# A change to a kernel

A Trainium2 kernel in Tile for eight cores. Each change is traced through the code before it is run; then its result is given, and at the end why.

## The inputs

From the reference program:

~~~python
D_MODEL = 1024
BATCH = 1
SEQ = 512
DEPTH = 1
GRID_W = 64
CTX_LEN = 256
D_MIX = D_MODEL
D_REC = D_MIX // 2
D_ATT = D_MIX - D_REC
HEAD_DIM = 64
N_ATT_HEADS = D_ATT // HEAD_DIM
N_REC_BLOCKS = 8
REC_BLOCK = D_REC // N_REC_BLOCKS
CONV_W = 4
CONV_PAD_LEFT = 2
LRU_C = 8.0
WIN_ROWS = 8
WIN_COLS = 16
D_FF = 2816
N_MOD = 9
RES_W_FFN = 0.5
EPS = 1e-6
NEG_INF = -1e30
C_RG = D_REC
C_Q = 2 * D_REC
C_K = C_Q + D_ATT
C_V = C_K + D_ATT
D_IN = C_V + D_ATT
kernel_name = "hybrid_rglru_natten_macaron_dit_layer"
_drawn_inputs = setup_float32
def setup_float32(seed: int = 0) -> dict:
    key = jax.random.key(0)
    ks = jax.random.split(key, 24)
    nrm = jax.random.normal
    f32 = jnp.float32
    lam_u = jax.random.uniform(ks[20], (DEPTH, 2, D_REC), f32, 0.9, 0.999)
    a0 = lam_u ** (1.0 / LRU_C)
    return {
        "x": nrm(ks[0], (BATCH, SEQ, D_MODEL), f32),
        "c": nrm(ks[1], (BATCH, D_MODEL), f32),
        "ctx": nrm(ks[2], (BATCH, CTX_LEN, D_MODEL), f32),
        "c_ctx": nrm(ks[3], (D_MODEL,), f32),
        "w_mod": nrm(ks[4], (DEPTH, D_MODEL, N_MOD * D_MODEL), f32) * D_MODEL ** -0.5,
        "b_mod": nrm(ks[5], (DEPTH, N_MOD * D_MODEL), f32) * 0.02,
        "norm_pre": 1.0 + 0.05 * nrm(ks[6], (DEPTH, 3, D_MODEL), f32),
        "norm_post": 1.0 + 0.05 * nrm(ks[7], (DEPTH, 3, D_MODEL), f32),
        "ffn1_w_gu": nrm(ks[8], (DEPTH, D_MODEL, 2 * D_FF), f32) * D_MODEL ** -0.5,
        "ffn1_w_down": nrm(ks[9], (DEPTH, D_FF, D_MODEL), f32) * D_FF ** -0.5,
        "ffn2_w_gu": nrm(ks[10], (DEPTH, D_MODEL, 2 * D_FF), f32) * D_MODEL ** -0.5,
        "ffn2_w_down": nrm(ks[11], (DEPTH, D_FF, D_MODEL), f32) * D_FF ** -0.5,
        "w_in": nrm(ks[12], (DEPTH, D_MODEL, D_IN), f32) * D_MODEL ** -0.5,
        "w_out": nrm(ks[13], (DEPTH, D_MIX, D_MODEL), f32) * D_MIX ** -0.5,
        "conv_w": nrm(ks[14], (DEPTH, CONV_W, D_REC), f32) * CONV_W ** -0.5,
        "conv_b": nrm(ks[15], (DEPTH, D_REC), f32) * 0.02,
        "lru_wa": nrm(ks[16], (DEPTH, 2, N_REC_BLOCKS, REC_BLOCK, REC_BLOCK), f32) * REC_BLOCK ** -0.5,
        "lru_ba": nrm(ks[17], (DEPTH, 2, D_REC), f32) * 0.02,
        "lru_wx": nrm(ks[18], (DEPTH, 2, N_REC_BLOCKS, REC_BLOCK, REC_BLOCK), f32) * REC_BLOCK ** -0.5,
        "lru_bx": nrm(ks[19], (DEPTH, 2, D_REC), f32) * 0.02,
        "lru_lambda": jnp.log(a0) - jnp.log1p(-a0),
        "na_rpb": nrm(ks[21], (DEPTH, N_ATT_HEADS, 2 * WIN_ROWS - 1, 2 * WIN_COLS - 1), f32) * 0.1,
    }
def setup_float32(seed=0):
    import zlib
    import numpy as np
    out = dict(_drawn_inputs(seed))
    spreads = {}
    factors = {'conv_b': 3.67, 'lru_ba': 49.223, 'lru_bx': 8.0, 'na_rpb': 50.909}
    for name, (base, spread) in spreads.items():
        noise = np.random.default_rng([zlib.crc32(name.encode()), seed]).standard_normal(out[name].shape)
        drawn = base * np.exp(spread * noise) if base else spread * noise
        out[name] = __import__('jax').numpy.asarray(drawn.astype(out[name].dtype))
    for name, factor in factors.items():
        out[name] = (out[name] * factor).astype(out[name].dtype)
    return out
def setup_inputs():
    return {k: jnp.asarray(v).astype(jnp.bfloat16) for k, v in setup_float32(0).items()}
~~~

## The kernel

This version passes the check below.

~~~python
import numpy as np
import concourse.bass as bass
from concourse import mybir
BF = mybir.dt.bfloat16
F32 = mybir.dt.float32
AF = mybir.ActivationFunctionType
OP = mybir.AluOpType
AX = mybir.AxisListType
GROUPS = [list(range(8))]
ALL = ("core_a", "core_b", "hbm")
DFF = 352
EPS = 1e-6
def input_shard_spec():
    return {
        "x": (None, ALL, None),
        "ctx": (None, ALL, None),
        "ffn1_w_down": (None, ALL, None),
        "ffn2_w_down": (None, ALL, None),
        "conv_w": (None, None, ALL),
        "conv_b": (None, ALL),
        "lru_wa": (None, None, ALL, None, None),
        "lru_wx": (None, None, ALL, None, None),
        "lru_ba": (None, None, ALL),
        "lru_bx": (None, None, ALL),
        "lru_lambda": (None, None, ALL),
        "na_rpb": (None, ALL, None, None),
    }
def _consts():
    import ml_dtypes
    bf = ml_dtypes.bfloat16
    eye = np.eye(128, dtype=bf)
    anti = np.ascontiguousarray(np.eye(128)[::-1]).astype(bf)
    masks = np.zeros((128, 3, 8, 32), np.float32)
    for p in range(128):
        c = 15 - (p % 16)
        for b, lo in enumerate((max(c, 8), c, min(c, 8))):
            m = np.full(32, -1e30, np.float32)
            m[lo : lo + 16] = 0.0
            masks[p, b] = m
    return eye, anti, masks.astype(bf).reshape(128, 768)
def kernel(tc, ins, outs):
    nc = tc.nc
    T, V, S, G, SP = nc.tensor, nc.vector, nc.scalar, nc.gpsimd, nc.sync
    out = outs[0]
    pid = SP.partition_id()
    eye_np, anti_np, masks_np = _consts()
    eye_d = nc.inline_tensor(eye_np, name="eye_const")
    anti_d = nc.inline_tensor(anti_np, name="anti_const")
    mask_d = nc.inline_tensor(masks_np, name="mask_const")
    from contextlib import ExitStack
    es = ExitStack()
    with es:
        ET = mybir.EngineType
        es.enter_context(tc.manual_schedule(engines={ET.PE, ET.Activation, ET.DVE, ET.SP}))
        sb = es.enter_context(tc.sbuf_pool(name="sb", bufs=1))
        wk = es.enter_context(tc.sbuf_pool(name="wk", bufs=2))
        pf = es.enter_context(tc.psum_pool(name="pf", bufs=6))
        pt = es.enter_context(tc.psum_pool(name="pt", bufs=2))
        dr = es.enter_context(tc.tile_pool(name="dr", bufs=1, space=bass.MemoryType.DRAM))
        def st(shape, dt, name, tag=None):
            return sb.tile(shape, dt, name=name, tag=tag or name)
        SYNC = mybir.DependencyInfo(mybir.DependencyClass.Sync, mybir.DependencyReason.DATA)
        def table(name):
            S.preload_act_table_set(name)
        LNEXP = "natural_log_exp_and_others"
        TANH = "exp_and_others"
        SILU = "silu_and_others"
        xo = st([96, 1024], BF, "xo")
        eye = st([128, 128], BF, "eye")
        ct = st([128, 2, 8], BF, "ct")
        SP.dma_start(out=xo[0:64, :], in_=ins["x"][0])
        S.dma_start(out=eye[:], in_=eye_d[:, :])
        S.dma_start(out=xo[64:96, :], in_=ins["ctx"][0])
        S.dma_start(out=ct[:, 0, :], in_=ins["c"].rearrange("o (p k) -> (o p) k", k=8))
        S.dma_start(out=ct[:, 1, :], in_=ins["c_ctx"].rearrange("(p k) -> p k", k=8))
        wm = ins["w_mod"][0].rearrange("(p k) c -> p k c", k=8)
        wm1 = st([128, 8, 256], BF, "wm1")
        SP.dma_start(out=wm1[:], in_=wm[:, :, bass.ds(pid * 256, 256)])
        vec = st([120, 128], BF, "vec")
        SP.dma_start(out=vec[0:72, :], in_=ins["b_mod"].rearrange("o (t p) -> (o t) p", p=128))
        SP.dma_start(out=vec[72:96, :], in_=ins["norm_pre"].rearrange("o i (k p) -> (o i k) p", p=128))
        SP.dma_start(out=vec[96:120, :], in_=ins["norm_post"].rearrange("o i (k p) -> (o i k) p", p=128))
        gu, dn = [], []
        for f in (1, 2):
            gu.append(st([128, 8, 2 * DFF], BF, f"gu{f}"))
            dn.append(st([128, 3, 1024], BF, f"dn{f}"))
        def load_gu(i):
            src = ins[f"ffn{i+1}_w_gu"][0].rearrange("(k p) c -> p k c", p=128)
            return [
                SP.dma_start(
                    out=gu[i][:, k0 : k0 + 4, h * DFF : (h + 1) * DFF],
                    in_=src[:, k0 : k0 + 4, bass.ds(pid * DFF + h * 2816, DFF)],
                )
                for h in range(2)
                for k0 in (0, 4)
            ]
        def load_dn(i):
            src = ins[f"ffn{i+1}_w_down"][0]
            return [
                SP.dma_start(out=dn[i][:, 0:2, :], in_=src[0:256, :].rearrange("(k p) d -> p k d", p=128)),
                SP.dma_start(out=dn[i][0:96, 2, :], in_=src[256:352, :]),
            ]
        gate_loads = load_gu(0)
        ones = st([128, 128], BF, "ones")
        V.memset(ones[:], 1.0 / 1024)
        epst = st([128, 1], F32, "epst")
        V.memset(epst[:], EPS)
        tiny = st([128, 1], F32, "tiny")
        V.memset(tiny[:], 1e-18)
        wm2 = st([128, 8, 1024], BF, "wm2", "wm2")
        win = st([128, 8, 320], BF, "win")
        prm = st([128, 8], BF, "prm")
        wab = st([128, 2, 128], BF, "wab")
        V.memset(wab[:], 0.0)
        anti = st([128, 128], BF, "anti")
        msk = st([128, 3, 256], BF, "msk")
        zz = st([1, 64], BF, "zz")
        V.memset(zz[:], 0.0)
        bias = st([128, 8, 32], BF, "bias")
        wout = st([128, 8, 1024], BF, "wout")
        r1 = dr.tile([1, 512], BF, name="r1")
        r2 = dr.tile([1, 15 * 16 * 32], BF, name="r2")
        r1a, r2a = r1[:], r2[:]
        def load_vectors():
            with nc.allow_non_contiguous_dma(reason="tiny per-channel vectors"):
                for j, nme in enumerate(("lru_ba", "lru_bx", "lru_lambda")):
                    S.dma_start(out=prm[:, j : j + 1], in_=ins[nme].rearrange("o d (c u) -> (o d c) u", u=1))
                for d in range(2):
                    S.dma_start(out=prm[d * 64 : d * 64 + 64, 3:4], in_=ins["conv_b"].rearrange("o (c u) -> (o c) u", u=1))
                S.dma_start(out=prm[0:64, 4:8], in_=ins["conv_w"][0].rearrange("k c -> c k"))
        def load_bias(step):
            if step == 0:
                SP.dma_start(out=r1[0:1, 0:8], in_=zz[0:1, 0:8])
                SP.dma_start(out=r1[0:1, 473:512], in_=zz[0:1, 0:39])
                SP.dma_start(out=r1[0:1, 8:473], in_=ins["na_rpb"].rearrange("o h a b -> o (h a b)"))
            elif step == 1:
                SP.dma_start(
                    out=r2a.rearrange("o (a c j) -> (o a) c j", a=15, c=16),
                    in_=bass.AP(r1a.tensor, r1a.offset, [[31, 15], [1, 16], [1, 32]]),
                )
            else:
                SP.dma_start(out=bias[:], in_=bass.AP(r2a.tensor, r2a.offset, [[32, 128], [512, 8], [1, 32]]))
        def load_mixer():
            load_bias(2)
            SP.dma_start(out=anti[:], in_=anti_d[:, :])
            SP.dma_start(out=msk[:], in_=mask_d[:, :].rearrange("p (b j) -> p b j", b=3))
            for j, nme in enumerate(("lru_wa", "lru_wx")):
                for d in range(2):
                    SP.dma_start(out=wab[d * 64 : d * 64 + 64, j, d * 64 : d * 64 + 64], in_=ins[nme][0, d, 0])
            wi = ins["w_in"][0].rearrange("(k p) c -> p k c", p=128)
            for o, g in enumerate((1, 0, 3, 2, 4)):
                SP.dma_start(out=win[:, :, o * 64 : (o + 1) * 64], in_=wi[:, :, bass.ds(pid * 64 + g * 512, 64)])
        load_bias(0)
        def bck(a, n):
            return a.unsqueeze(2).to_broadcast([128, 8, n])
        def bct(a, n):
            return a.unsqueeze(1).to_broadcast([128, 8, n])
        def sumsq(parts, n):
            ps = pt.tile([128, n], F32, name="prms", tag="ptr")
            k = 0
            for y in parts:
                kk = y.shape[1]
                sq = wk.tile([128, kk, n], BF, name=f"sq{kk}_{n}", bufs=4)
                S.activation(sq[:], y, AF.Square)
                yield
                for j in range(kk):
                    T.matmul(ps[:], lhsT=ones[:], rhs=sq[:, j, :], start=(k == 0), stop=(k == 7))
                    k += 1
            return ps
        def rstd(ps, n):
            l = wk.tile([128, n], F32, name=f"ln{n}", bufs=3)
            S.activation(l[:], ps[:], AF.Ln, bias=epst[:])
            yield
            r = wk.tile([128, n], F32, name=f"rs{n}", bufs=3)
            S.activation(r[:], l[:], AF.Exp, scale=-0.5)
            yield
            return r
        def scaled(parts, g, n):
            z = wk.tile([128, 8, n], F32, name=f"pz{n}", bufs=3)
            k = 0
            for y in parts:
                kk = y.shape[1]
                V.tensor_tensor(z[:, k : k + kk, :], y, g[:, k : k + kk].unsqueeze(2).to_broadcast([128, kk, n]), op=OP.mult)
                k += kk
            return z
        def prenorm(x, n, gs, h):
            gg, sh = gs
            gen = sumsq([x], n)
            next(gen)
            z = scaled([x], gg, n)
            ps = yield from rest(gen)
            yield
            r = yield from rstd(ps, n)
            V.tensor_tensor(z[:], z[:], bct(r[:], n), op=OP.mult)
            yield
            V.tensor_tensor(h, z[:], bck(sh[:], n), op=OP.add)
            yield
        def rest(gen):
            return (yield from gen)
        def postnorm(parts, x, n, g, o):
            gen = sumsq(parts, n)
            for _ in parts:
                next(gen)
            ps = yield from rest(gen)
            yield
            z = scaled(parts, g, n)
            r = yield from rstd(ps, n)
            V.tensor_tensor(z[:], z[:], bct(r[:], n), op=OP.mult)
            yield
            V.tensor_tensor(o, z[:], x, op=OP.add)
            yield
        def run(*tasks):
            todo = [[s, g] for s, g in tasks]
            step = 0
            while todo:
                for t in list(todo):
                    if t[0] <= step:
                        try:
                            next(t[1])
                        except StopIteration:
                            todo.remove(t)
                step += 1
        def mod_tiles(w, n, name):
            ps = pf.tile([128, n, 2], F32, name="pmod", tag="f")
            for t in range(n):
                for k in range(8):
                    T.matmul(ps[:, t, :], lhsT=w[:, k, t * 128 : (t + 1) * 128], rhs=sc[:, :, k],
                             start=(k == 0), stop=(k == 7))
            mine = st([128, 2 * n], F32, name + "m")
            V.tensor_copy(mine[:], ps[:].rearrange("p t v -> p (t v)"))
            return mine
        def mvec(m, v):
            if m < 2:
                return e1[:].rearrange("p r (i v) -> p (r i) v", v=2)[:, m * 8 : m * 8 + 8, v]
            return e2[:].rearrange("p r (i v) -> p (r i) v", v=2)[:, m * 8 - 16 : m * 8 - 8, v]
        def shift_scale(i, v):
            sh = st([128, 8], F32, f"sh{i}{v}")
            V.tensor_tensor(sh[:], mvec(3 * i, v), vecT[:, 24 * i : 24 * i + 8], op=OP.add)
            sl = st([128, 8], F32, f"sl{i}{v}")
            V.tensor_tensor(sl[:], mvec(3 * i + 1, v), vecT[:, 24 * i + 8 : 24 * i + 16], op=OP.add)
            gg = st([128, 8], F32, f"gg{i}{v}")
            V.scalar_tensor_tensor(gg[:], sl[:], 1.0, vecT[:, 72 + 8 * i : 80 + 8 * i], op0=OP.add, op1=OP.mult)
            return gg, sh
        def gate_vec(i, v, rw):
            a = st([128, 8], F32, f"ga{i}{v}")
            V.tensor_tensor(a[:], mvec(3 * i + 2, v), vecT[:, 24 * i + 16 : 24 * i + 24], op=OP.add)
            g = st([128, 8], F32, f"gt{i}{v}")
            V.scalar_tensor_tensor(g[:], a[:], rw, vecT[:, 96 + 8 * i : 104 + 8 * i], op0=OP.mult, op1=OP.mult)
            return g
        def collective(outs_, n):
            return tc.collective(replica_groups=GROUPS, shared_outs=outs_, sems=n)
        def send(cc, i, dst, src, repeat=None, rearrange=None):
            kw = {"repeat": repeat} if repeat else {"rearrange": rearrange}
            inc = cc.remote_dma_broadcast_einops(dst, src, remote_sem=cc.sems[i], **kw)
            cc.wait_inc(cc.sems[i], inc, acquire=[dst])
            return cc.last_trigger.ins
        AGF = "R p f -> S p R f"
        AGK = "R p k t -> S p R k t"
        A2A = "R p S f -> S p R f"
        CH = (("c", slice(64, 96), 1), ("a", slice(0, 32), 0), ("b", slice(32, 64), 0))
        MT = [(0, 128), (128, 128), (256, 96)]
        def half(nm):
            return slice(0, 32) if nm == "a" else slice(32, 64)
        def hdst(nm, h_c, h_l):
            return h_c[:] if nm == "c" else h_l[:, :, :, half(nm)]
        def hview(nm, k, h_c, h_l):
            return h_c[:, :, k, :] if nm == "c" else h_l[:, :, k, half(nm)]
        def gate_up(i, rhs, n, act):
            for m, (o, w) in enumerate(MT):
                ps = pf.tile([128, 2, n], F32, name="pgu", tag="f")
                for h in range(2):
                    for k in range(8):
                        T.matmul(ps[0:w, h, :], lhsT=gu[i][:, k, h * DFF + o : h * DFF + o + w], rhs=rhs(k),
                                 start=(k == 0), stop=(k == 7))
                sg = wk.tile([128, n], BF, name=f"sg{n}")
                S.activation(sg[0:w, :], ps[0:w, 0, :], AF.Silu)
                V.tensor_tensor(act[0:w, m, :], ps[0:w, 1, :], sg[0:w, :], op=OP.mult)
                yield
        def down(i, act, part):
            for f in range(0, 8, 2):
                ps = pf.tile([128, 2, 256], F32, name="pdn", tag="f")
                for j in range(2):
                    for m, (o, w) in enumerate(MT):
                        T.matmul(ps[:, j, :], lhsT=dn[i][0:w, m, (f + j) * 128 : (f + j + 1) * 128],
                                 rhs=act[0:w, m, :], start=(m == 0), stop=(m == 2))
                src = ps[:].rearrange("p j (s t) -> p s j t", s=8)
                if (f // 2) % 2 == 0:
                    V.tensor_copy(part[:, :, f : f + 2, :], src)
                else:
                    S.activation(part[:, :, f : f + 2, :], src, AF.Copy)
                yield
        def down_send(cc, slot, i, act, dst):
            part = wk.tile([128, 8, 8, 32], BF, name="part")
            yield from down(i, act, part)
            send(cc, slot, dst, part[:].rearrange("p s k t -> p s (k t)"), rearrange=A2A)
        def add_parts(rv):
            parts = []
            for q in range(2):
                ps = pf.tile([128, 4, 32], F32, name="prd", tag="f")
                for r in range(8):
                    T.matmul(ps[:].rearrange("p k t -> p (k t)"), lhsT=eye[:], rhs=rv[:, r, q * 128 : q * 128 + 128],
                             start=(r == 0), stop=(r == 7))
                parts.append(ps[:])
            return parts
        table(LNEXP)
        ce = st([128, 16], F32, "ce")
        ctf = ct[:].rearrange("p v k -> p (v k)")
        S.activation(ce[:], ctf, AF.Exp, scale=-1.0)
        V.tensor_scalar(ce[:], ce[:], 1.0, None, op0=OP.add)
        V.reciprocal(ce[:], ce[:])
        sc = st([128, 2, 8], BF, "sc")
        V.tensor_tensor(sc[:].rearrange("p v k -> p (v k)"), ctf, ce[:], op=OP.mult)
        x0 = st([128, 8, 96], F32, "x0")
        e1 = st([128, 8, 4], F32, "mod1e")
        e2 = st([128, 8, 14], F32, "mod2e")
        hc = st([128, 8, 8, 32], BF, "hc")
        hl = st([128, 8, 8, 64], BF, "hl", "hl")
        acts = {nm: st([128, 3, 256], BF, f"act{nm}") for nm in "cab"}
        with collective([e1[:], e2[:], hc[:], hl[:]], 5) as cc:
            for q in range(2):
                px = pt.tile([128, 4, 96], BF, name="ptr")
                for k in range(4):
                    T.transpose(px[:, k, :], xo[:, (4 * q + k) * 128 : (4 * q + k + 1) * 128], eye[0:96, 0:96])
                V.tensor_copy(x0[:, 4 * q : 4 * q + 4, :], px[:])
            m1 = mod_tiles(wm1, 2, "mod1")
            trig = send(cc, 0, e1[:], m1[:], AGF)
            for ld in gate_loads[2:]:
                tc.add_manual_dep(ld.ins, trig.name, SYNC, reason="after the first gather")
            xh = st([128, 8, 96], F32, "xh", "xh")
            hpre = {}
            def first_norm():
                ps = yield from sumsq([x0[:, 0:4, :], x0[:, 4:8, :]], 96)
                r0 = yield from rstd(ps, 96)
                hpre["r"] = r0
            run((0, first_norm()))
            table(SILU)
            load_vectors()
            pv = pt.tile([128, 120], BF, name="ptr")
            T.transpose(pv[:], vec[:], eye[0:120, 0:120])
            vecT = st([128, 120], F32, "vecT")
            V.tensor_copy(vecT[:], pv[:])
            for i, (nm, sl, v) in enumerate(CH):
                V.tensor_tensor(xh[:, :, sl], x0[:, :, sl], bct(hpre["r"][:, sl], 32), op=OP.mult)
                if i != 2:
                    gs0 = shift_scale(0, v)
                t = wk.tile([128, 8, 32], F32, name="pn32")
                V.tensor_tensor(t[:], xh[:, :, sl], bck(gs0[0][:], 32), op=OP.mult)
                h = st([128, 8, 32], BF, f"h0own{nm}")
                V.tensor_tensor(h[:], t[:], bck(gs0[1][:], 32), op=OP.add)
                trig = send(cc, i + 1, hdst(nm, hc, hl), h[:], AGK)
            first = load_dn(0)[0]
            tc.add_manual_dep(first.ins, trig.name, SYNC, reason="after the first gathers")
            load_bias(1)
            SP.dma_start(out=wm2[:, :, 0:896], in_=wm[:, :, bass.ds(pid * 896 + 2048, 896)])
            load_mixer()
            for nm, sl, v in CH[0:2]:
                for _ in gate_up(0, lambda k: hview(nm, k, hc, hl), 256, acts[nm]):
                    pass
            prf = st([128, 8], F32, "prf")
            V.tensor_copy(prf[:, 0:4], prm[:, 0:4])
            V.tensor_copy(prf[0:64, 4:8], prm[0:64, 4:8])
            hb = st([128, 2], F32, "hb")
            V.tensor_scalar(hb[:], prf[:, 0:2], 0.5, None, op0=OP.mult)
            diag = st([64, 4, 128], BF, "diag")
            for j in range(4):
                for d in range(2):
                    V.tensor_scalar(diag[:, j, d * 64 : d * 64 + 64], eye[0:64, 0:64], prf[0:64, 4 + j : 5 + j], None, op0=OP.mult)
            bm = st([128, 3, 4, 8, 16], BF, "bm")
            bsum = st([128, 3, 8, 32], BF, "bsum")
            for b in range(3):
                G.tensor_tensor(bsum[:, b, :, :], bias[:], msk[:, b, :].rearrange("p (r j) -> p r j", j=32), op=OP.add)
            G.memset(bm[:, :, 0:2], -1e30)
            G.memset(bm[:, :, 2:4], 0.0)
            G.tensor_copy(bm[:, 0, 0, :, 0:8], bsum[:, 0, :, 8:16])
            G.tensor_copy(bm[:, 0, 1, :, :], bsum[:, 0, :, 16:32])
            G.tensor_copy(bm[:, 1, 0, :, :], bsum[:, 1, :, 0:16])
            G.tensor_copy(bm[:, 1, 1, :, :], bsum[:, 1, :, 16:32])
            G.tensor_copy(bm[:, 2, 0, :, :], bsum[:, 2, :, 0:16])
            G.tensor_copy(bm[:, 2, 1, :, 8:16], bsum[:, 2, :, 16:24])
            m2 = mod_tiles(wm2, 7, "mod2")
            send(cc, 4, e2[:], m2[:], AGF)
            gub = gate_up(0, lambda k: hview("b", k, hc, hl), 256, acts["b"])
            next(gub)
            gv0 = {v: gate_vec(0, v, 0.5) for v in (1, 0)}
            gs1 = {v: shift_scale(1, v) for v in (1, 0)}
            for _ in gub:
                pass
        h1c = st([128, 8, 8, 32], BF, "h1c", "hc")
        h1l = st([128, 8, 8, 64], BF, "h1l")
        rv = {nm: st([128, 8, 256], BF, f"rv{nm}") for nm in "cab"}
        x1 = {"c": st([128, 8, 32], F32, "x1c")}
        x1l = st([128, 8, 64], F32, "x1l")
        x1["a"], x1["b"] = x1l[:, :, 0:32], x1l[:, :, 32:64]
        x1["c"] = x1["c"][:]
        xpc = st([64, 259], BF, "xpc")
        xpl = st([64, 515], BF, "xpl")
        for t_, n in ((xpc, 256), (xpl, 512)):
            V.memset(t_[:, 0:2], 0.0)
            V.memset(t_[:, n + 2 : n + 3], 0.0)
        gr = st([64, 512], F32, "gr")
        qT = st([64, 4, 8, 16], BF, "qT")
        kc = st([64, 256], BF, "kc")
        kT = st([64, 8, 64], BF, "kT")
        VG = [[(0, 0, 8), (8, 56, 8)], [(0, 8, 16)], [(0, 24, 16)], [(0, 40, 16)]]
        kt = [kT[:].rearrange("p r (g c) -> p r g c", c=8)[:, :, 0::7, :]] + [kT[:, :, 8 + 16 * g : 24 + 16 * g] for g in range(3)]
        vt = [st([64, 8, 16], BF, f"vt{g}") for g in range(4)]
        vtc = st([64, 256], BF, "vtc")
        vl = st([128, 4, 64], BF, "vl")
        vc = st([128, 2, 64], BF, "vc")
        def v_tokens(dst, src):
            pvv = pt.tile([128, 64], BF, name="pvv", tag="ptr")
            T.transpose(pvv[:], src, eye[0:64, 0:64])
            V.tensor_copy(dst, pvv[:])
        def project(nm, psl, o, w):
            for k in range(8):
                T.matmul(psl, lhsT=win[:, k, o : o + w], rhs=hview(nm, k, h1c, h1l), start=(k == 0), stop=(k == 7))
        def nat(ap, c0):
            return ap.rearrange("p (r c) -> p r c", c=64)[:, :, c0 : c0 + 32]
        xl = st([128, 768], BF, "xl")
        ta = st([128, 768], F32, "ta", "xh")
        tx = st([128, 768], F32, "tx")
        av = st([128, 768], F32, "av")
        th = st([128, 768], F32, "th")
        q1 = st([128, 768], F32, "q1")
        uu = st([128, 768], F32, "uu")
        hcs = st([128, 256], F32, "hcs")
        hf = st([128, 256], F32, "hf")
        hs = st([128, 512], BF, "hs")
        SEG = [slice(0, 256), slice(256, 512), slice(512, 768)]
        pj = {}
        def grid(t_, lo):
            return t_[lo : lo + 64, :].rearrange("p (r c) -> p r c", c=32)
        def proj(nm, o, w):
            pj[nm, o] = pf.tile([w, 256], F32, name="pin", tag="f")
            project(nm, pj[nm, o][:], o, w)
            return pj[nm, o]
        def out_v(nm):
            c0 = 0 if nm == "a" else 32
            p2 = grid(pj[nm, 256], 0)
            for g, pieces in enumerate(VG):
                for o, g0, w in pieces:
                    lo, hi = max(g0, c0), min(g0 + w, c0 + 32)
                    if lo < hi:
                        V.tensor_copy(vt[g][:, :, o + lo - g0 : o + hi - g0], p2[:, :, lo - c0 : hi - c0])
        def out_x(nm):
            c0 = 0 if nm == "a" else 32
            V.tensor_copy(nat(xpl[:, 2:514], c0), grid(pj[nm, 0], 64))
        def out_g(nm):
            c0 = 0 if nm == "a" else 32
            S.activation(nat(gr[:], c0), grid(pj[nm, 0], 0), AF.Copy)
            gelu_poly(c0)
        def out_k(nm):
            c0 = 0 if nm == "a" else 32
            V.tensor_copy(kT[:, :, c0 : c0 + 32], grid(pj[nm, 128], 0))
        def out_q(nm):
            c0 = 0 if nm == "a" else 32
            for b in range(2):
                S.activation(qT[:, c0 // 16 + b, :, :], grid(pj[nm, 128], 64)[:, :, 16 * b : 16 * b + 16], AF.Copy, scale=0.125)
        g1 = st([64, 512], F32, "g1")
        def gelu_poly(c0):
            o, i = nat(g1[:], c0), nat(gr[:], c0)
            G.tensor_tensor(o, i, i, op=OP.mult)
            G.tensor_scalar(o, o, 0.044715, 1.0, op0=OP.mult, op1=OP.add)
            G.tensor_tensor(o, o, i, op=OP.mult)
        def conv_mm(src, t0):
            ps = pf.tile([128, 256], F32, name="pcv", tag="f")
            for j in range(4):
                T.matmul(ps[:], lhsT=diag[:, j, :], rhs=src[:, t0 + j : t0 + j + 256], start=(j == 0), stop=(j == 3))
            return ps
        def conv_f(ps, seg):
            V.tensor_scalar(xl[0:64, seg], ps[0:64, :], prf[0:64, 3:4], None, op0=OP.add)
        def conv_b(ps, seg):
            S.activation(xl[64:128, seg], ps[64:128, ::-1], AF.Identity, bias=prf[64:128, 3:4])
        def gate_tanh(tt):
            for j, dst in ((0, ta), (1, tx)):
                ps = pf.tile([128, 256], F32, name="pcv", tag="f")
                T.matmul(ps[:], lhsT=wab[:, j, :], rhs=xl[:, tt], start=True, stop=True)
                S.activation(dst[:, tt], ps[:], AF.Tanh, bias=hb[:, j : j + 1], scale=0.5)
        def gate_decay(tt):
            S.activation(av[:, tt], ta[:, tt], AF.Exp, bias=lam[:, 2:3], scale=lam[:, 2:3])
            S.activation(th[:, tt], ta[:, tt], AF.Tanh, bias=lam[:, 1:2], scale=lam[:, 1:2])
            G.tensor_tensor(q1[:, tt], av[:, tt], av[:, tt], op=OP.mult)
        def gate_q(tt):
            V.scalar_tensor_tensor(q1[:, tt], q1[:, tt], 1.0, th[:, tt], op0=OP.add, op1=OP.mult)
        def gate_u(tt):
            V.scalar_tensor_tensor(uu[:, tt], tx[:, tt], 1.0, xl[:, tt], op0=OP.add, op1=OP.mult)
        def drive_act(tt):
            S.activation(q1[:, tt], q1[:, tt], AF.Ln, bias=tiny[:], scale=0.25)
            S.activation(q1[:, tt], q1[:, tt], AF.Exp, scale=0.5)
        def drive_mul(tt):
            V.tensor_tensor(uu[:, tt], uu[:, tt], q1[:, tt], op=OP.mult)
        GRP = ((0, 1), (1, 2), (2, 3), (3, 0))
        pss, pes, sms = {}, {}, {}
        def score_bias(b):
            kind = (0, 1, 1, 2)[b]
            pss[b] = pf.tile([128, 512], F32, name="pss", tag="f")
            T.matmul(pss[b][:], lhsT=anti[:], rhs=bm[:, kind].rearrange("p i r c -> p (i r c)"), start=True, stop=False)
        def scores(b):
            ps = pss[b]
            qb = qT[:, b, :, :].rearrange("p r c -> p (r c)")
            for i, g in enumerate(GRP[b]):
                T.matmul(ps[:, 128 * i : 128 * i + 128], lhsT=qb, rhs=kt[g], start=False, stop=False)
            T.matmul(ps[:, 256:512], lhsT=qb, rhs=kc[:], start=False, stop=True)
        def row_max(b):
            mx = wk.tile([128, 1], F32, name="mx", bufs=4)
            V.tensor_reduce(mx[:], pss[b][:], axis=AX.X, op=OP.max, negate=True)
            sms[b] = mx
        def expo(b):
            pe = wk.tile([128, 512], BF, name="pe", bufs=4)
            sm = wk.tile([128, 1], F32, name="sm", bufs=4)
            S.activation(pe[:], pss[b][:], AF.Exp, bias=sms[b][:], accum_out=sm[:])
            pes[b] = (pe, sm)
        def normalise(b):
            pe, sm = pes[b]
            V.reciprocal(sm[:], sm[:])
            V.tensor_scalar(pe[:], pe[:], sm[:], None, op0=OP.mult)
        ptts, pos = {}, {}
        def flip(b):
            ptts[b] = pt.tile([128, 4, 128], BF, name="ptr")
            for i in range(4):
                T.transpose(ptts[b][:, i, :], pes[b][0][:, i * 128 : i * 128 + 128], eye[:])
        def flip_out(b):
            pT = wk.tile([128, 4, 128], BF, name="pT")
            V.tensor_copy(pT[:], ptts[b][:])
            ptts[b] = pT
        def values(b):
            vals = [vl[:, GRP[b][0], :], vl[:, GRP[b][1], :], vc[:, 0, :], vc[:, 1, :]]
            po = pf.tile([128, 128], F32, name="po", tag="f")
            for i in range(4):
                T.matmul(po[64:128, :], lhsT=vals[i], rhs=ptts[b][:, i, :], start=(i == 0), stop=(i == 3))
            S.activation(ycat[64:128, :].rearrange("p (r c) -> p r c", c=64)[:, :, 16 * b : 16 * b + 16],
                         po[64:128, :].rearrange("p (r c) -> p r c", c=16), AF.Copy)
        ycat = st([128, 512], BF, "ycat")
        lam = st([128, 4], F32, "lam")
        lt = st([128, 2], F32, "lt")
        def lam_params():
            S.activation(lt[:, 0:1], prf[:, 2:3], AF.Abs)
            S.activation(lt[:, 0:1], lt[:, 0:1], AF.Exp, scale=-1.0)
            S.activation(lt[:, 0:1], lt[:, 0:1], AF.Ln, bias=1.0)
            V.tensor_scalar(lt[:, 1:2], prf[:, 2:3], -1.0, 0.0, op0=OP.mult, op1=OP.max)
            V.tensor_tensor(lam[:, 0:1], lt[:, 0:1], lt[:, 1:2], op=OP.add)
            V.tensor_scalar(lam[:, 1:2], lam[:, 0:1], 4.0, None, op0=OP.mult)
            V.tensor_scalar(lam[:, 2:3], lam[:, 0:1], -4.0, None, op0=OP.mult)
        with collective([t_[:] for t_ in rv.values()] + [h1c[:], h1l[:]], 6) as cc:
            def chain(i, nm, sl, v):
                parts = add_parts(rv[nm])
                yield from postnorm(parts, x0[:, :, sl], 32, gv0[v], x1[nm])
                h = st([128, 8, 32], BF, f"h1own{nm}")
                yield from prenorm(x1[nm], 32, gs1[v], h[:])
                trigs.append(send(cc, 3 + i, hdst(nm, h1c, h1l), h[:], AGK))
            trigs = []
            run(*[(4 * i, down_send(cc, i, 0, acts[nm], rv[nm][:])) for i, (nm, _, _) in enumerate(CH)])
            table(LNEXP)
            lam_params()
            run(*[((0, 2, 5)[i], chain(i, *ch)) for i, ch in enumerate(CH)])
            trig = trigs[-1]
        gv1 = gate_vec(1, 0, 1.0)
        gs2 = shift_scale(2, 0)
        gv2 = gate_vec(2, 0, 0.5)
        first = load_gu(1)[0]
        tc.add_manual_dep(first.ins, trig.name, SYNC, reason="after the second gathers")
        load_dn(1)
        SP.dma_start(out=wout[0:64, :, :], in_=ins["w_out"][0, 0:512, :].rearrange("(k p) d -> p k d", p=64))
        SP.dma_start(out=wout[64:128, :, :], in_=ins["w_out"][0, 512:1024, :].rearrange("(k p) d -> p k d", p=64))
        table(TANH)
        s0, s1, s2 = SEG
        pc = proj("c", 64, 128)
        V.tensor_copy(xpc[:, 2:258], pc[0:64, :])
        S.activation(kc[:], pc[64:128, :], AF.Copy)
        proj("a", 0, 128)
        out_x("a")
        out_g("a")
        proj("a", 128, 128)
        out_q("a")
        out_k("a")
        p_ = conv_mm(xpc, 0)
        conv_f(p_, s0)
        conv_b(p_, s0)
        proj("b", 0, 128)
        out_x("b")
        gate_tanh(s0)
        proj("b", 128, 128)
        out_g("b")
        out_k("b")
        p0 = conv_mm(xpl, 0)
        p1 = conv_mm(xpl, 256)
        conv_f(p0, s1)
        conv_b(p1, s1)
        conv_f(p1, s2)
        conv_b(p0, s2)
        out_q("b")
        pc2 = proj("c", 256, 64)
        S.activation(vtc[:], pc2[:], AF.Copy)
        proj("a", 256, 64)
        gate_tanh(s1)
        out_v("a")
        proj("b", 256, 64)
        gate_tanh(s2)
        for b in range(4):
            score_bias(b)
            scores(b)
        row_max(0)
        gate_decay(s0)
        gate_decay(s1)
        out_v("b")
        row_max(1)
        gate_u(s0)
        gate_q(s0)
        gate_u(s1)
        gate_q(s1)
        gate_decay(s2)
        row_max(2)
        gate_u(s2)
        expo(0)
        gate_q(s2)
        row_max(3)
        expo(1)
        S.activation(g1[:], g1[:], AF.Tanh, scale=0.7978845608028654)
        table(LNEXP)
        for t_ in range(2):
            v_tokens(vc[:, t_, :], vtc[:, t_ * 128 : t_ * 128 + 128])
        for g in range(4):
            v_tokens(vl[:, g, :], vt[g][:].rearrange("p r c -> p (r c)"))
        normalise(0)
        flip(0)
        drive_act(s0)
        drive_act(s1)
        normalise(1)
        flip(1)
        drive_act(s2)
        drive_mul(s0)
        V.tensor_tensor_scan(hcs[:], av[:, s0], uu[:, s0], 0.0, op0=OP.mult, op1=OP.add)
        drive_mul(s1)
        V.tensor_tensor_scan(hf[:], av[:, s1], uu[:, s1], hcs[:, 255:256], op0=OP.mult, op1=OP.add)
        drive_mul(s2)
        V.tensor_tensor_scan(hs[:, 256:512], av[:, s2], uu[:, s2], hf[:, 255:256], op0=OP.mult, op1=OP.add)
        flip_out(0)
        expo(2)
        flip_out(1)
        expo(3)
        values(0)
        S.activation(hs[:, 0:256], hf[:], AF.Copy)
        values(1)
        normalise(2)
        flip(2)
        flip_out(2)
        normalise(3)
        flip(3)
        flip_out(3)
        values(2)
        G.tensor_scalar(g1[:], g1[:], 1.0, 0.5, op0=OP.add, op1=OP.mult)
        G.tensor_tensor(g1[:], g1[:], gr[:], op=OP.mult)
        values(3)
        py = pf.tile([64, 512], F32, name="py", tag="f")
        T.matmul(py[:], lhsT=eye[:, 0:64], rhs=hs[:], start=True, stop=False)
        T.matmul(py[:], lhsT=eye[:, 64:128], rhs=hs[:, ::-1], start=False, stop=True)
        V.tensor_tensor(ycat[0:64, :], g1[:], py[:], op=OP.mult)
        yr = st([128, 8, 64], BF, "yr")
        h2l = st([128, 8, 8, 64], BF, "h2l", "hl")
        rv2 = {nm: st([128, 8, 256], BF, f"rv2{nm}", f"rv{nm}") for nm in "ab"}
        fa = st([64, 8, 1024], BF, "fa", "wm2")
        x2 = st([128, 8, 64], F32, "x2")
        x3 = st([128, 8, 64], BF, "x3")
        with collective([yr[:], h2l[:], fa[:]] + [t_[:] for t_ in rv2.values()], 7) as cc:
            send(cc, 0, yr[:], ycat[:].rearrange("p (s t) -> p s t", s=8), rearrange=A2A)
            pw = [pf.tile([128, 4, 64], F32, name="pwo", tag="f") for _ in range(2)]
            for f in range(8):
                for k in range(8):
                    T.matmul(pw[f // 4][:, f % 4, :], lhsT=wout[:, k, f * 128 : (f + 1) * 128], rhs=yr[:, k, :],
                             start=(k == 0), stop=(k == 7))
            def mid(i, nm):
                sl = half(nm)
                yield from postnorm([p_[:, :, sl] for p_ in pw], x1[nm], 32, gv1, x2[:, :, sl])
                h = st([128, 8, 32], BF, f"h2own{nm}")
                yield from prenorm(x2[:, :, sl], 32, gs2, h[:])
                send(cc, 1 + i, h2l[:, :, :, sl], h[:], AGK)
            run(*[(2 * i, mid(i, nm)) for i, nm in enumerate("ab")])
            table(SILU)
            a2 = {}
            for nm in "ab":
                a2[nm] = st([128, 3, 256], BF, f"act2{nm}", f"act{nm}")
                for _ in gate_up(1, lambda k: h2l[:, :, k, half(nm)], 256, a2[nm]):
                    pass
            fo = st([64, 2, 512], BF, "fo")
            def last(i, nm):
                sl = half(nm)
                yield from postnorm(add_parts(rv2[nm]), x2[:, :, sl], 32, gv2, x3[:, :, sl])
                for q in range(2):
                    pz = pt.tile([64, 4, 128], BF, name="ptr")
                    for k in range(4):
                        T.transpose(pz[sl, k, :], x3[:, 4 * q + k, sl], eye[:])
                    src = pz[sl, :, :].rearrange("p k f -> p (k f)")
                    if q == 0:
                        V.tensor_copy(fo[sl, q, :], src)
                    else:
                        S.activation(fo[sl, q, :], src, AF.Copy)
                yield
                send(cc, 5 + i, fa[sl, :, :], fo[sl, :, :].rearrange("p q f -> p (q f)"), AGF)
                SP.dma_start(out=out[0].rearrange("(r t) d -> t r d", r=8)[sl, :, :], in_=fa[sl, :, :])
                yield
            run(*[(4 * i, down_send(cc, 3 + i, 1, a2[nm], rv2[nm][:])) for i, nm in enumerate("ab")])
            table(LNEXP)
            run(*[(4 * i, last(i, nm)) for i, nm in enumerate("ab")])
~~~

## The check

Each version is built for the chip and then run in the instruction-level simulator with its race detector on. The run must end, and the outputs must be finite and agree with the reference within bounds. A version can fail by a data race, a semaphore race, a deadlock, NaN or inf, wrong values, a read of memory that it has not written, or a refusal by the build. The simulator fills memory that was never written with NaN and refuses most reads of bytes that still belong to an earlier tile. Tile gives a tile its slot at its first write; tiles of one tag take their slots in the order in which the code first writes them, while other ready work may be reordered; a deadlock over slots is found when the kernel is built.

## Change 1, to the kernel above

~~~diff
--- before.py
+++ after.py
@@ -405,12 +405,13 @@
         kt = [kT[:].rearrange("p r (g c) -> p r g c", c=8)[:, :, 0::7, :]] + [kT[:, :, 8 + 16 * g : 24 + 16 * g] for g in range(3)]
         vt = [st([64, 8, 16], BF, f"vt{g}") for g in range(4)]
         vtc = st([64, 256], BF, "vtc")
-        vl = st([128, 4, 64], BF, "vl")
-        vc = st([128, 2, 64], BF, "vc")
-        def v_tokens(dst, src):
-            pvv = pt.tile([128, 64], BF, name="pvv", tag="ptr")
-            T.transpose(pvv[:], src, eye[0:64, 0:64])
-            V.tensor_copy(dst, pvv[:])
+        vv = st([128, 6, 64], BF, "vv")
+        def v_tokens():
+            pvv = pt.tile([128, 6, 64], BF, name="pvv", tag="ptr")
+            srcs = [vt[g][:].rearrange("p r c -> p (r c)") for g in range(4)] + [vtc[:, 0:128], vtc[:, 128:256]]
+            for j, src in enumerate(srcs):
+                T.transpose(pvv[:, j, :], src, eye[0:64, 0:64])
+            V.tensor_copy(vv[:], pvv[:])
         def project(nm, psl, o, w):
             for k in range(8):
                 T.matmul(psl, lhsT=win[:, k, o : o + w], rhs=hview(nm, k, h1c, h1l), start=(k == 0), stop=(k == 7))
@@ -454,8 +455,8 @@
             V.tensor_copy(kT[:, :, c0 : c0 + 32], grid(pj[nm, 128], 0))
         def out_q(nm):
             c0 = 0 if nm == "a" else 32
-            for b in range(2):
-                S.activation(qT[:, c0 // 16 + b, :, :], grid(pj[nm, 128], 64)[:, :, 16 * b : 16 * b + 16], AF.Copy, scale=0.125)
+            S.activation(qT[:, c0 // 16 : c0 // 16 + 2, :, :],
+                         grid(pj[nm, 128], 64).rearrange("p r (b c) -> p b r c", c=16), AF.Copy, scale=0.125)
         g1 = st([64, 512], F32, "g1")
         def gelu_poly(c0):
             o, i = nat(g1[:], c0), nat(gr[:], c0)
@@ -524,7 +525,7 @@
             V.tensor_copy(pT[:], ptts[b][:])
             ptts[b] = pT
         def values(b):
-            vals = [vl[:, GRP[b][0], :], vl[:, GRP[b][1], :], vc[:, 0, :], vc[:, 1, :]]
+            vals = [vv[:, j, :] for j in (*GRP[b], 4, 5)]
             po = pf.tile([128, 128], F32, name="po", tag="f")
             for i in range(4):
                 T.matmul(po[64:128, :], lhsT=vals[i], rhs=ptts[b][:, i, :], start=(i == 0), stop=(i == 3))
@@ -549,10 +550,12 @@
                 yield from prenorm(x1[nm], 32, gs1[v], h[:])
                 trigs.append(send(cc, 3 + i, hdst(nm, h1c, h1l), h[:], AGK))
             trigs = []
-            run(*[(4 * i, down_send(cc, i, 0, acts[nm], rv[nm][:])) for i, (nm, _, _) in enumerate(CH)])
-            table(LNEXP)
+            for i, (nm, _, _) in enumerate(CH):
+                if i == 2:
+                    table(LNEXP)
+                run((0, down_send(cc, i, 0, acts[nm], rv[nm][:])))
+            run(*[((0, 2, 5)[i], chain(i, *ch)) for i, ch in enumerate(CH)])
             lam_params()
-            run(*[((0, 2, 5)[i], chain(i, *ch)) for i, ch in enumerate(CH)])
             trig = trigs[-1]
         gv1 = gate_vec(1, 0, 1.0)
         gs2 = shift_scale(2, 0)
@@ -580,72 +583,69 @@
         out_x("b")
         gate_tanh(s0)
         proj("b", 128, 128)
-        out_g("b")
         out_k("b")
+        out_q("b")
         p0 = conv_mm(xpl, 0)
         p1 = conv_mm(xpl, 256)
+        out_g("b")
+        gate_decay(s0)
         conv_f(p0, s1)
         conv_b(p1, s1)
         conv_f(p1, s2)
         conv_b(p0, s2)
-        out_q("b")
         pc2 = proj("c", 256, 64)
-        S.activation(vtc[:], pc2[:], AF.Copy)
-        proj("a", 256, 64)
         gate_tanh(s1)
-        out_v("a")
-        proj("b", 256, 64)
         gate_tanh(s2)
         for b in range(4):
             score_bias(b)
             scores(b)
-        row_max(0)
-        gate_decay(s0)
-        gate_decay(s1)
-        out_v("b")
-        row_max(1)
         gate_u(s0)
         gate_q(s0)
+        row_max(0)
+        proj("a", 256, 64)
+        proj("b", 256, 64)
+        gate_decay(s1)
         gate_u(s1)
+        row_max(1)
+        gate_decay(s2)
         gate_q(s1)
-        gate_decay(s2)
+        gate_u(s2)
         row_max(2)
-        gate_u(s2)
         expo(0)
+        expo(1)
         gate_q(s2)
         row_max(3)
-        expo(1)
+        V.tensor_copy(vtc[:], pc2[:])
+        out_v("a")
+        out_v("b")
+        v_tokens()
         S.activation(g1[:], g1[:], AF.Tanh, scale=0.7978845608028654)
+        expo(2)
         table(LNEXP)
-        for t_ in range(2):
-            v_tokens(vc[:, t_, :], vtc[:, t_ * 128 : t_ * 128 + 128])
-        for g in range(4):
-            v_tokens(vl[:, g, :], vt[g][:].rearrange("p r c -> p (r c)"))
         normalise(0)
         flip(0)
+        normalise(1)
+        flip(1)
         drive_act(s0)
         drive_act(s1)
-        normalise(1)
-        flip(1)
         drive_act(s2)
+        normalise(2)
+        flip_out(0)
+        flip(2)
         drive_mul(s0)
         V.tensor_tensor_scan(hcs[:], av[:, s0], uu[:, s0], 0.0, op0=OP.mult, op1=OP.add)
+        expo(3)
+        flip_out(1)
+        values(0)
         drive_mul(s1)
         V.tensor_tensor_scan(hf[:], av[:, s1], uu[:, s1], hcs[:, 255:256], op0=OP.mult, op1=OP.add)
+        G.tensor_copy(hs[:, 0:256], hf[:])
+        values(1)
         drive_mul(s2)
-        V.tensor_tensor_scan(hs[:, 256:512], av[:, s2], uu[:, s2], hf[:, 255:256], op0=OP.mult, op1=OP.add)
-        flip_out(0)
-        expo(2)
-        flip_out(1)
-        expo(3)
-        values(0)
-        S.activation(hs[:, 0:256], hf[:], AF.Copy)
-        values(1)
-        normalise(2)
-        flip(2)
-        flip_out(2)
         normalise(3)
         flip(3)
+        V.tensor_tensor_scan(hs[:, 256:512], av[:, s2], uu[:, s2], hf[:, 255:256], op0=OP.mult, op1=OP.add)
+        flip_out(2)
         flip_out(3)
         values(2)
         G.tensor_scalar(g1[:], g1[:], 1.0, 0.5, op0=OP.add, op1=OP.mult)
@@ -698,6 +698,8 @@
                 send(cc, 5 + i, fa[sl, :, :], fo[sl, :, :].rearrange("p q f -> p (q f)"), AGF)
                 SP.dma_start(out=out[0].rearrange("(r t) d -> t r d", r=8)[sl, :, :], in_=fa[sl, :, :])
                 yield
-            run(*[(4 * i, down_send(cc, 3 + i, 1, a2[nm], rv2[nm][:])) for i, nm in enumerate("ab")])
-            table(LNEXP)
+            for i, nm in enumerate("ab"):
+                if i == 1:
+                    table(LNEXP)
+                run((0, down_send(cc, 3 + i, 1, a2[nm], rv2[nm][:])))
             run(*[(4 * i, last(i, nm)) for i, nm in enumerate("ab")])
~~~

### Trace

1. Hunks in order.
 - (a) `vl`, `vc` become `vv` [128,6,64]; six `pvv` tiles become one [128,6,64] tile of tag `ptr`.
 - (b) `out_q` writes two blocks of `qT` in one activation.
 - (c) `values` indexes `vv`.
 - (d) The three `down_send` tasks run one after another, `table(LNEXP)` goes before the third, and `lam_params()` follows the chains.
 - (e) The mixer order changes: `out_q("b")` rises, `out_g("b")` falls, `gate_decay(s0)` rises, the V projections and `vtc` fall (tag `f`, 6 slots), the copy to `vtc` goes to Vector, `hs[:, 0:256]` goes to GpSimd, and expo/flip/values are reordered (tags `ptr`, 2 slots, and `pT`, 2 slots).
 - (f) The last two `down_send` tasks are serialised around `table(LNEXP)`.

2. Hunk (a), shapes. Each `T.transpose(pvv[:, j, :], src, eye[0:64, 0:64])` takes [64,128] to [128,64]. `vt[g]` flattens to 8*16 = 128 columns; `vtc[:, 0:128]` and `vtc[:, 128:256]` are 128 wide. The tile is 6*64*2 = 768 bytes, inside one 2 KiB bank. Offsets are j*128 bytes and each run has 64 elements, so every bf16 pair is one aligned word. Does a later transpose spoil an earlier one? The Trainium skill's PSUM page says such a transpose overwrites and clears bits, not data, so several in one bank are fine where nothing accumulates, and nothing does here. The copy `V.tensor_copy(vv[:], pvv[:])` reads all 768 bytes, all written.

3. Hunk (c), indices. `GRP[3] = (3, 0)` gives `vv` 3, 0, 4, 5. Score columns 0:128 and 128:256 use `kt[3]` and `kt[0]`, and 256:512 is `kc`; entries 4 and 5 hold context tokens 0:128 and 128:256. For b = 0: 0, 1, 4, 5. All match. The names `vl` and `vc` occur nowhere else in the printed code. SBUF use is 768 bytes per partition before and after.

4. Hunk (b). `grid(pj[nm, 128], 64)` is [64,8,32]; with c=16 the rearrange gives [64,2,8,16], steps 16, 32, 1. The output `qT[:, c0 // 16 : c0 // 16 + 2, :, :]` is [64,2,8,16], blocks 0:2 for "a" and 2:4 for "b". Element (b,r,c) comes from column 32r+16b+c, as in the removed loop. ScalarE may read PSUM, and three free dims are within an access pattern. Values are unchanged.

5. Hunk (d). Old order: task i starts at step 4i; `down` yields four times, so step 4 runs send 0 and then the first piece of task 1. The serial form gives that same order. `part` has two buffers; the third needs the first send's read, written earlier. `down` on ScalarE uses only `AF.Copy`, which the skill's ScalarE page lists among the fillers in every set. `lam_params` uses Abs, Exp, Ln under LNEXP and still precedes `table(TANH)`. Is `lam` read before it is written? Its first read is in `gate_decay(s0)`, later. `trigs[-1]` is still the "b" send.

6. Hunk (e), data order up to the scores. `gate_decay(s0)` reads `ta[:, s0]`, written by `gate_tanh(s0)` earlier, and `lam`. `scores(b)` reads `qT`, `kT`, `kc`: `out_k("b")`, `out_q("b")` stand before. `out_g("b")` reads `pj["b", 0]`, whose slot stays held until that read. `gate_q(s1)` follows `gate_decay(s1)`, whose GpSimd multiply writes `q1`; `gate_q(s2)` follows `gate_decay(s2)`; both `gate_u` follow the tanh writes of `tx`.

7. Slots of tag `f`. Before `pc2`, `p0` and `p1` coexist with b0 and b128: 4; `pc2` makes 5. The `gate_tanh` tiles for s1 can need a seventh, but b0 and b128 are freed by `out_g`, `out_q`, `out_k`, all earlier in their queues. Then `pss` 0 to 3 come with `pc2` still held: 5. `proj("a", 256, 64)` is 6. `proj("b", 256, 64)` is the seventh. Is this a deadlock?

8. What frees a slot for the seventh: `expo(0)` (the last reader of `pss[0]`), or `V.tensor_copy(vtc[:], pc2[:])`. Both are written after the blocked projection, on other engines. ScalarE must pass `gate_decay(s1)`, `gate_decay(s2)`, then `expo(0)`; these need `ta`, `lam` and `row_max(0)`. Vector must pass `gate_u(s0)`, `gate_q(s0)`, `row_max(0)`; they need `tx`, `xl`, `q1`, `th`. GpSimd's `q1` product needs only `av`, and its gelu work only `gr`. None needs PE work at or after `proj("b", 256, 64)`. Vector later reaches the `vtc` copy without that projection too; `out_v("b")`, its first reader, comes after. Since the tile takes its slot at first write while ready work elsewhere goes on, PE waits and is released. There is no cycle, though it is the one place where the release is written after the taker.

9. Slots of `ptr`: `pvv`, flip 0, then flip 1 needs `pvv` back; its Vector copy precedes `normalise(0)`. Flip 2 needs `flip_out(0)`, which follows `normalise(2)`, fed by `expo(2)`; that needs only `row_max(2)`. Flip 3 needs `flip_out(1)`, which precedes `normalise(3)`. On PE: flip 0, 1, 2, values 0, 1, flip 3. `expo(3)` waits on `row_max(3)` and ScalarE's drive work only, with `values(0)`'s copy behind it. Nothing closes a loop.

10. `pT`, two slots: `flip_out(2)` needs `values(0)` done, `flip_out(3)` needs `values(1)`. Both stand earlier on PE and need only pT 0, pT 1 and `vv`. `po` tiles: a256 and b256 are freed by `out_v` before `v_tokens`, so at most `pss[3]` and a few `po` are live, well under six.

11. `vt` and `vtc` before `v_tokens`: `vtc` copy, `out_v("a")`, `out_v("b")` come directly ahead on Vector. VG pieces: g=0 takes 0:8 and 56:64, g=2 takes 24:32 from "a" and 32:40 from "b", so all is written.

12. Scans: `hcs`, `hf`, `hs[:, 256:512]` keep their carry order. `G.tensor_copy(hs[:, 0:256], hf[:])` is SBUF to SBUF, legal on GpSimd; `hf` is written just before, and the `py` matmuls read `hs` after both writers under Tile's tracked dependency. The scan of the other half writes disjoint columns. `g1` is finished by GpSimd's polynomial before ScalarE's Tanh, and by that before GpSimd's last two operations.

13. Tables: Tanh on `g1` and `expo(2)` precede `table(LNEXP)`; afterwards ScalarE runs Ln, Exp and Copy, all in that set.

14. Hunk (f): as in step 5; `a2` is complete before LNEXP, and the remaining `down` uses Copy.

15. Weighing: no wrong index, unwritten read or lost dependency appears. The riskiest access is the first write of `proj("b", 256, 64)`, a seventh tile of a six-slot tag; it is closed by `expo(0)`, reachable on ScalarE without that projection. If anything fails, a slot deadlock at build is the likeliest. The forecast is a pass.

Verdict before the run: it passes the check (chance of passing: 80 in 100).

### Result

The version passed the check.

## Why change 1 passed

A near version deadlocked:

~~~text
concourse.bass_interp.DeadlockException: Deadlock detected!
Tile pvv_1137 (needed by I-1138, InstMatmult from kernel.py::412) is waiting for a slot of tag 'ptr' of pool 'pt' (bufs=2); all of that tag's slots are held by ptr_1125, ptr_1132.
If the tiles on a line above must be live at the same time, raise bufs= for their tag or give some of them another tag.
Core 0, ins I-1139, InstTensorCopy from kernel.py::413 deadlocked waiting for instruction I-1138, InstMatmult from kernel.py::412 to complete in instruction I-1139
Core 0, ins I-1141, InstMatmult from kernel.py::412 deadlocked waiting for instruction I-1138, InstMatmult from kernel.py::412 to start in instruction I-1141
[cut]
~~~

From that version to this one:

~~~diff
--- before.py
+++ after.py
@@ -406,10 +406,11 @@
         vt = [st([64, 8, 16], BF, f"vt{g}") for g in range(4)]
         vtc = st([64, 256], BF, "vtc")
-        vl = st([128, 4, 64], BF, "vl")
-        vc = st([128, 2, 64], BF, "vc")
-        def v_tokens(dst, src):
-            pvv = pt.tile([128, 64], BF, name="pvv", tag="ptr")
-            T.transpose(pvv[:], src, eye[0:64, 0:64])
-            V.tensor_copy(dst, pvv[:])
+        vv = st([128, 6, 64], BF, "vv")
+        def v_tokens():
+            pvv = pt.tile([128, 6, 64], BF, name="pvv", tag="ptr")
+            srcs = [vt[g][:].rearrange("p r c -> p (r c)") for g in range(4)] + [vtc[:, 0:128], vtc[:, 128:256]]
+            for j, src in enumerate(srcs):
+                T.transpose(pvv[:, j, :], src, eye[0:64, 0:64])
+            V.tensor_copy(vv[:], pvv[:])
         def project(nm, psl, o, w):
             for k in range(8):
@@ -525,5 +526,5 @@
             ptts[b] = pT
         def values(b):
-            vals = [vl[:, GRP[b][0], :], vl[:, GRP[b][1], :], vc[:, 0, :], vc[:, 1, :]]
+            vals = [vv[:, j, :] for j in (*GRP[b], 4, 5)]
             po = pf.tile([128, 128], F32, name="po", tag="f")
             for i in range(4):
@@ -618,4 +619,5 @@
         out_v("a")
         out_v("b")
+        v_tokens()
         S.activation(g1[:], g1[:], AF.Tanh, scale=0.7978845608028654)
         expo(2)
@@ -625,8 +627,4 @@
         normalise(1)
         flip(1)
-        for t_ in range(2):
-            v_tokens(vc[:, t_, :], vtc[:, t_ * 128 : t_ * 128 + 128])
-        for g in range(4):
-            v_tokens(vl[:, g, :], vt[g][:].rearrange("p r c -> p (r c)"))
         drive_act(s0)
         drive_act(s1)
~~~

The place most easily broken is the two-slot tag `ptr`. `pvv` shares it with the tiles of `flip`, and a flip's slot comes back only with `flip_out`. In this version `v_tokens()` stands before `normalise(0)` and `flip(0)`, so `pvv` takes a slot while no flip holds one, and its Vector copy stands ahead of `normalise(0)`. Then the first two flips can hold both slots, and `flip(2)` and `flip(3)` wait for `flip_out(0)` and `flip_out(1)`, each written ahead of them.

The near version ran its `v_tokens` loops after `flip(1)`. The message shows the result: `pvv_1137` waits for a slot, and both are held by `ptr_1125` and `ptr_1132`, the tiles of `flip(0)` and `flip(1)`. Only `flip` makes tiles named `ptr` in that stretch, and the numbers fit: six between the two tiles, for four transposes and the two instructions of `normalise(1)`, and four more before `pvv_1137`. Vector is manually scheduled, so `I-1139`, a copy waiting for `I-1138`, stands ahead of `flip_out(0)`, the first line that would free a slot. The transpose waits for the slot, the copy for the transpose, and the release sits behind the copy.

The kernel before the change also placed its six calls ahead of `normalise(0)`. The deciding rule comes from the message plus the code's order: all slots of a tag held, with the release queued behind the waiting tile's own reader. The deadlock was found at build, so that version was never run.

On a chip. No chip run of this version is shown, and a pass in the simulator leaves that open.

The trace in hindsight. The forecast was right. Step 9 decided it: `pvv`, then flip 0, then "flip 1 needs `pvv` back; its Vector copy precedes `normalise(0)`", which is the order the near version broke. Step 15 ranked the seventh tile of tag `f` above the `ptr` order. That recounts to four `pss` tiles, `pc2` and two V projections against six slots, and the pass settles in favour of step 8 that this wait resolves. The near run stopped on `ptr` instead. No step rested on left-out lines.

To carry over. When a step that borrows a shared PSUM tag is moved among other users of that tag, count the slots held at its first write and check that the releasing read is not queued, on the same engine, behind the mover's own reader.
